# A change to a kernel

A Trainium2 kernel in raw Bass. Each change is traced through the code before it is run; then its result is given, and at the end why.

## The inputs

From the reference program:

~~~python
D_MODEL = 1024
BATCH = 1
SEQ = 1024
DEPTH = 2
MEM_LEN = 256
MIX_W = D_MODEL
GROUP_W = MIX_W // 4
N_FOX_HEADS = 4
N_SB_HEADS = 4
N_MLA_HEADS = 4
N_MEM_HEADS = 4
HEAD_DIM = GROUP_W // 4
MLA_Q_RANK = 256
MLA_KV_RANK = 128
MLA_NOPE = HEAD_DIM
MLA_ROPE = 32
MLA_V = GROUP_W // N_MLA_HEADS
ROPE_THETA = 10000.0
BLOCK_Q = 128
LN_EPS = 1e-5
RMS_EPS = 1e-6
FOX_FORGET_BIAS_INIT = 3.0
DEEPNORM_ALPHA = (2 * DEPTH) ** 0.25
DEEPNORM_BETA = (8 * DEPTH) ** -0.25
SPLIT_SIZES = (GROUP_W, GROUP_W, GROUP_W, N_FOX_HEADS,
               GROUP_W, GROUP_W, GROUP_W,
               MLA_Q_RANK, MLA_KV_RANK, MLA_ROPE,
               GROUP_W,
               MIX_W)
IN_COLS = sum(SPLIT_SIZES)
DEPTH_2 = 1
HEAD_DIM_2 = 64
ATTN_GROUPS = ((128, 1), (512, 4), (2048, 16))
ATTN_HEADS_PER_GROUP = 4
ATTN_HEADS = ATTN_HEADS_PER_GROUP * len(ATTN_GROUPS)
ATTN_WIDTH = ATTN_HEADS * HEAD_DIM_2
ATTN_OUT_WIDTH = ATTN_HEADS_PER_GROUP * HEAD_DIM_2
ATTN_BLOCK = 128
def setup_inputs(seed=0):
    out = dict(first_inputs(seed))
    for name, value in second_inputs(seed + 1).items():
        if name != "x":
            out[name + "_2"] = value
    return out
def setup_inputs(seed=0):
    import zlib
    import numpy as np
    out = dict(_drawn_inputs(seed))
    spreads = {}
    factors = {'mem': 3.482,
     'mem_ln_g': 8.0,
     'mem_ln_b': 8.0,
     'b_forget': 64.0,
     'mla_q_norm_g': 8.0,
     'w_mla_q_up': 3.08,
     'mla_kv_norm_g': 8.0,
     'w_mem_kv': 3.199,
     'norm_mix_post_2': 3.861,
     'norm_ffn_pre_2': 3.501,
     'norm_ffn_post_2': 4.11,
     'iclr_a0_2': 5.992,
     'k_k_2': 2.959,
     'k_a_2': 2.832,
     'gn_w_2': 3.976,
     'gn_b_2': 8.0}
    for name, (base, spread) in spreads.items():
        noise = np.random.default_rng([zlib.crc32(name.encode()), seed]).standard_normal(out[name].shape)
        drawn = base * np.exp(spread * noise) if base else spread * noise
        out[name] = __import__('jax').numpy.asarray(drawn.astype(out[name].dtype))
    for name, factor in factors.items():
        out[name] = (out[name] * factor).astype(out[name].dtype)
    return out
~~~

## The kernel

This version passes the check below. Parts that the changes do not touch are left out, as marked.

~~~python
from contextlib import ExitStack
import numpy as np
import concourse.bass as bass
from concourse import mybir
F32 = mybir.dt.float32
F32R = mybir.dt.float32r
I32 = mybir.dt.int32
ALU = mybir.AluOpType
ACT = mybir.ActivationFunctionType
AX = mybir.AxisListType
P = 128
D = 1024
S = 1024
KT = D // P
NT = S // P
# ... lines 16 to 24 left out
class Stage:
    def __init__(self, k, name):
# ... lines 27 to 29 left out
        self.before = k.stages[-1].sems if k.stages else []
        k.stages.append(self)
    def sem(self, what):
        s = self.scope.enter_context(self.k.nc.semaphore(f"{self.name}_{what}"))
        self.sems.append(s)
        return s
# ... lines 36 to 41 left out
def loop_edge(k, weights=()):
# ... lines 43 to 49 left out
    while k.stages:
# ... lines 51 to 54 left out
        self.psum = ctx.enter_context(nc.psum_tensor("banks", [P, 8, HALF], F32))
        self.stages = []
        ctx.enter_context(nc.allow_non_contiguous_dma(reason="vectors of gains are laid on the partitions"))
    def sem(self, name):
        return self.ctx.enter_context(self.nc.semaphore(name))
# ... lines 60 to 63 left out
    def over(self, name, shape, at, dt=F32R):
        return self.nc.alloc_sbuf_tensor_at(name, shape, dt, offset=at)
    def twofold(self, name, shape, ctx):
        at = self.next_place()
        value = self.sb(f"{name}_value", shape, ctx=ctx)
        return value, self.over(f"{name}_low", shape, at)
    def bank(self, b, n=HALF, p0=0, p1=P):
# ... lines 71 to 80 left out
        mm = nc.tensor.matmul(out, lhs, rhs, start=(i == 0), stop=(i == len(pairs) - 1))
# ... lines 82 to 101 left out
class SplitWeights:
    def __init__(self, k, high, two, prefix, sources, slots, ctx, more=None):
        self.more = more or {}
        self.k, self.high, self.two, self.src, self.slots = k, high, two, sources, slots
        self.loaded = [ctx.enter_context(k.nc.semaphore(f"{prefix}_loaded_{c}")) for c in range(len(sources))]
    def load(self, eng, c):
        eng.dma_start(self.two[self.slots[c]][0][:, :, 0:self.src[c].shape[-1]], self.src[c]).then_inc(self.loaded[c], 16)
        for at, src in self.more.get(c, ()):
# ... lines 110 to 116 left out
    def split(self, pool, chunks, rounded, done, used=None, first=0):
        nc = self.k.nc
        for n, c in enumerate(chunks):
# ... lines 120 to 130 left out
            last.then_inc(done, 1)
# ... lines 132 to 134 left out
def split_gemm(nc, out, pairs, first=True, last=True):
# ... lines 136 to 141 left out
def split_transpose_stage(k, name, src, high, low, scale=None, shift=None, store=None, prefetch=(), splits=(), w=None):
    value, low = low
    nc = k.nc
    st = Stage(k, name)
# ... lines 146 to 148 left out
    with nc.Block() as block:
        @block.sync
        def _(sp):
            st.clear_previous(sp)
            for c in prefetch:
# ... lines 154 to 168 left out
        def _(act):
            for g in range(2 * KT):
                c = g // 2
                act.wait_ge(turned, g + 1)
                if scale is None:
# ... lines 174 to 191 left out
class Condition:
    def __init__(self, k, a, number, weights, sums, rows):
        self.k, self.number, self.weights, self.sums = k, number, weights, sums
        self.bias = [rows[:, 256 * i:256 * (i + 1)] for i in range(2)]
        self.gain = [rows[:, 512 + 256 * i:768 + 256 * i] for i in range(2)]
# ... lines 197 to 201 left out
        part, at = divmod(self.column(j), D)
# ... lines 203 to 205 left out
        part, at = divmod(self.column(j), D)
        if part in POST_PART:
            return self.k.post_home[POST_PART[part]:POST_PART[part] + 1, at:at + 256]
        row = 8 * MOD_SLOT[part] + at // P
# ... lines 210 to 216 left out
    def loaded_rows(self, j):
        return 16 * sum(2 if self.gain_source(i) is not None else 1 for i in range(j % 2, j + 1, 2))
# ... lines 219 to 221 left out
        at = self.column(j)
        sp.dma_start(self.weights[j % 2], self.ada[:, :, at:at + 256]).then_inc(self.weights_here[j % 2], 16)
    def load_rows(self, sp, j):
        if j >= 2:
            sp.wait_ge(self.rows_away[j % 2], 16 * (j // 2))
        at = self.column(j)
        sp.dma_start(self.bias[j % 2], self.ada_b[0:1, at:at + 256]).then_inc(self.rows_here[j % 2], 16)
        gain = self.gain_source(j)
        if gain is not None:
# ... lines 231 to 294 left out
def project_stage(k, name, groups, w=None, loads=(), prefetch=(), tail=None, nbanks=8, first=0, tail_act=None,
# ... lines 296 to 299 left out
    st = Stage(k, name)
# ... lines 301 to 306 left out
    for g, (c, shape, pairs, who, _) in enumerate(groups):
        last_of[c] = g
        order[who].append(g)
    def region(g):
        p0, p1, n = groups[g][1]
        return k.psum[p0:p1, first + g % nbanks, 0:n]
    with nc.Block() as block:
        @block.sync
        def _(sp):
# ... lines 316 to 332 left out
            for c in prefetch:
# ... lines 334 to 341 left out
        def _(pe):
            seen = set()
            for g, (c, shape, pairs, who, _) in enumerate(groups):
                if c is not None and c not in seen:
# ... lines 346 to 350 left out
                if g >= nbanks:
                    former = groups[g - nbanks][3]
# ... lines 353 to 357 left out
            if quiet:
                g = len(groups) - nbanks
                pe.wait_ge(evac[groups[g][3]], order[groups[g][3]].index(g) + 1)
                hold_clock(k, k.psum[:, first + g % nbanks, 0:P], quiet)
        @block.vector
        def _(dve):
# ... lines 364 to 369 left out
            for i, g in enumerate(order["dve"]):
# ... lines 371 to 373 left out
                groups[g][4](region(g)).then_inc(evac["dve"], 1)
# ... lines 375 to 379 left out
        def _(act):
            if lead_act:
                lead_act(act)
            for i, g in enumerate(order["act"]):
# ... lines 384 to 386 left out
                groups[g][4](region(g)).then_inc(evac["act"], 1)
# ... lines 388 to 401 left out
def moving(nc, who, dst, scale=None):
    if scale is None:
# ... lines 404 to 407 left out
def transpose_stage(k, name, src, dst, channel_tiles, scale=None, shift=None, prefetch=(), w=None):
    nc = k.nc
    st = Stage(k, name)
# ... lines 411 to 413 left out
    with nc.Block() as block:
        @block.sync
        def _(sp):
            st.clear_previous(sp)
            for c in prefetch:
# ... lines 419 to 430 left out
        def _(dve):
            for g in range(1, n, 2):
# ... lines 433 to 435 left out
                if scale is None:
                    nc.vector.tensor_copy(out, k.bank(g % 8)).then_inc(evac["dve"], 1)
                else:
                    nc.vector.tensor_scalar(out, k.bank(g % 8), scale[:, c:c + 1],
                                            shift[:, c:c + 1] if shift is not None else 0.0,
                                            ALU.mult, ALU.add).then_inc(evac["dve"], 1)
        @block.scalar
        def _(act):
            for g in range(0, n, 2):
# ... lines 445 to 447 left out
                if scale is None:
                    nc.scalar.copy(out, k.bank(g % 8)).then_inc(evac["act"], 1)
                else:
                    nc.scalar.activation(out, k.bank(g % 8), ACT.Identity, scale=scale[:, c:c + 1],
                                         bias=shift[:, c:c + 1] if shift is not None else 0.0).then_inc(evac["act"], 1)
def stick_units():
    columns = {(p, half): [(p, half, b) for b in range(4 * half + 4)] for p in range(2) for half in range(2)}
# ... lines 455 to 457 left out
def stick_attention(k, name, qt, kt, values, out, z_bufs, sp_bufs, p_bufs, keep_bufs, w=None, splits=(), late=(), late_load=None):
    nc = k.nc
    st = Stage(k, name)
# ... lines 461 to 464 left out
    units = stick_units()
    N = len(units)
    first = [max(0, P * b - HALF * half) for p, half, b in units]
    diagonal = [b >= 4 * half for p, half, b in units]
    n_diagonal = [sum(diagonal[:u + 1]) for u in range(N)]
    half_rows = (slice(0, 64), slice(64, P))
    values_done, values_moved = st.sem("value_products_done"), st.sem("values_moved")
    faded_before = [sum(1 for x in units[:u + 1] if x[2]) for u in range(N)]
    def z(u):
        return logs(u)
    def logs(u, c0=None, c1=HALF):
        return k.psum[:, 2 * (u % 3):2 * (u % 3) + 2, first[u] if c0 is None else c0:c1]
    def part(bufs, u, c0=None, c1=HALF):
        return bufs[u % len(bufs)].rearrange("p (e n) -> p e n", e=2)[:, :, first[u] if c0 is None else c0:c1]
    def total(u):
        p, half, b = units[u]
        return out(p)[:, half * HALF + first[u]:(half + 1) * HALF]
    with nc.Block() as block:
# ... lines 483 to 488 left out
        def _(pe):
            def do_scores(u):
                if u >= 3:
                    pe.wait_ge(weights_ready, u - 2)
                p, half, b = units[u]
# ... lines 494 to 511 left out
            def do_sum(u):
                p, half, b = units[u]
# ... lines 514 to 537 left out
        def _(act):
# ... lines 539 to 549 left out
            def exponent(u):
                act.wait_ge(tails, u + 1)
                if diagonal[u]:
# ... lines 553 to 569 left out
        def _(dve):
            def softplus(u):
# ... lines 572 to 576 left out
                if diagonal[u]:
# ... lines 578 to 587 left out
            def add(u):
                acc = total(u)
                if units[u][2]:
# ... lines 591 to 604 left out
            for it in range(N + 2):
                if it == 0:
                    value_moves(0)
                if it < N:
                    softplus(it)
                if it == 1:
                    value_moves(2)
                if it >= 2:
                    add(it - 2)
                if it < N and diagonal[it]:
# ... lines 615 to 632 stand in the diff
    blocks = [sum(n for _, n in rows) for _, rows in units]
    pieces = [-(-2 * n // 4) for n in blocks]
    before = [sum(pieces[:u]) for u in range(N + 1)]
    first_col = [2 * sum(len(rows) for _, rows in units[:u]) for u in range(N)]
    half = (slice(0, 64), slice(64, P))
    low, total, inverse = k.rowmax, k.negmax, k.inverse_sum
    def rows_at(u):
        at, found = 0, []
        for i, (t, n) in enumerate(units[u][1]):
# ... lines 642 to 647 stand in the diff
    def slot(e, at, n):
        return k.psum[:, 2 * e:2 * e + 2, :].rearrange("p b n -> p (b n)")[:, at * P:(at + n) * P]
    def cols(buf, u, e, at, n):
        at += e * blocks[u]
        return buf[u % 2][:, at * P:(at + n) * P]
    with nc.Block() as block:
        @block.sync
        def _(sp):
            st.clear_previous(sp)
            if late and prefetch:
                sp.wait_ge(late_done, len(late))
            for c in prefetch:
# ... lines 660 to 665 stand in the diff
            def do_ahead(i):
                chunk, pairs, n, move = ahead[i]
                if i >= 4:
                    pe.wait_ge(ahead_moved, i - 3)
                    pe.wait_ge(w.loaded[chunk], 16)
                gemm(nc, k.bank(4 + i % 4, n), pairs).then_inc(ahead_done, 1)
            def do_scores(u):
# ... lines 673 to 695 stand in the diff
                    c = before[u] + j
                    if j == 0:
                        pe.wait_ge(scaled, 2 * u + 1)
                    if 4 * j + 4 > blocks[u]:
                        pe.wait_ge(scaled, 2 * u + 2)
                    if c >= 2:
                        pe.wait_ge(moved, c - 1)
                    for i in range(4 * j, min(4 * j + 4, n)):
                        mm = nc.tensor.transpose(k.psum[:, 4 + c % 2, i % 4 * P:(i % 4 + 1) * P],
                                                 weights[u % 2][:, i * P:(i + 1) * P], k.ident)
                    mm.then_inc(turned, 1)
            def do_sum(u):
                p = units[u][0]
# ... lines 709 to 713 left out
                for i, t, at, n in rows_at(u):
# ... lines 715 to 719 left out
            for it in range(N + 2):
                if it < N:
                    do_scores(it)
                if it == 0:
                    if late_weights is not None:
# ... lines 725 to 728 left out
                    for i in range(len(ahead)):
                        do_ahead(i)
                if it == 1 and ahead:
                    pe.wait_ge(ahead_moved, len(ahead))
# ... lines 733 to 745 left out
        def _(dve):
            step = Chain(st, dve, "dve_step")
            def row_max(u):
                p = units[u][0]
                for e in range(2):
                    dve.wait_ge(scores_done, 2 * u + e + 1)
                    if diagonal is not None:
                        for i, t, at, n in rows_at(u):
                            s = slot(e, at + n - 1, 1)
                            last = nc.vector.tensor_tensor(s, s, diagonal, ALU.add)
                        last.then_inc(masked, 1)
                        dve.wait_ge(masked, 2 * u + e + 1)
                    if bias is not None and u == p * len(pair_units):
                        dve.wait_ge(bias_here[2 * p + e], 16)
                    for i, t, at, n in rows_at(u):
                        s = slot(e, at, n)
                        if bias is not None:
# ... lines 763 to 767 left out
            def scale(u):
                for e in range(2):
                    dve.wait_ge(exp_done, 2 * u + e + 1)
                    n_rows = len(units[u][1])
                    step(nc.vector.reciprocal(column(inverse, u, e, 0, n_rows), column(total, u, e, 0, n_rows)))
                    for i, t, at, n in rows_at(u):
# ... lines 774 to 776 left out
            def out_move(u):
                p = units[u][0]
                dve.wait_ge(summed, u + 1)
                for i, t, at, n in rows_at(u):
# ... lines 781 to 789 left out
        def _(act):
            nc.scalar.preload_act_table_set("natural_log_exp_and_others")
            def exponent(u, e):
# ... lines 793 to 795 left out
                for i, t, at, n in rows_at(u):
                    last = nc.scalar.activation(cols(weights, u, e, at, n), slot(e, at, n), ACT.Exp, scale=-1.0,
# ... lines 798 to 806 left out
            for it in range(N + 1):
# ... lines 808 to 813 left out
                if it == 0:
# ... lines 815 to 817 left out
                    for i, (chunk, pairs, n, move_ahead) in enumerate(ahead):
                        act.wait_ge(ahead_done, i + 1)
                        move_ahead(k.bank(4 + i % 4, n)).then_inc(ahead_moved, 1)
# ... lines 821 to 824 left out
    half = 16
# ... lines 826 to 836 left out
    q, key = np.arange(P)[:, None], np.arange(P)[None, :]
# ... lines 838 to 843 left out
HEAD_SCALE = 0.125
# ... lines 845 to 847 left out
def common_tensors(k):
# ... lines 849 to 856 left out
    k.causal_add = k.consts[:, P:2 * P]
# ... lines 858 to 860 left out
    k.one = k.sb("one", [P, 1])
# ... lines 862 to 874 left out
    k.sb("before_blocks", [P, 8])
    k.two_base = k.next_place()
CHUNKS = range(20)
(C_FL, C_FQ, C_FK, C_FV, C_SQ, C_SK, C_SV, C_CQ, C_CKV, C_MQ, C_MK, C_MV, C_GATE, _, _, _, C_OUT, _, _, _) = CHUNKS
SLOT_OF = {C_FL: 4, C_FQ: 0, C_FK: 1, C_FV: 3, C_MQ: 0, C_MK: 1, C_MV: 5, C_OUT + 2: 2, C_OUT + 3: 3}
FORGET_COLS = 32
class Holder:
    pass
def first_block(k, a):
    nc = k.nc
# ... lines 885 to 893 stand in the diff
        one_mixed = k.over("first_mixed", [P, KT, S], k.x_at, F32)
        h_high = k.over("h_high", [P, KT, S], k.ht_at)
        two_at = k.next_place()
        two_value, two_low = k.twofold("second", [P, KT, S], own)
        two_mixed = k.over("second_mixed", [P, KT, S], two_at, F32)
        heads_at = k.next_place()
        qt = k.sb("queries", [P, 4, S], ctx=own)
        kt = k.sb("keys", [P, 4, S], ctx=own)
        mixed_high = k.over("mixed_high", [P, KT, S], heads_at)
        low_t = k.over("latents_channel_major", [P, 3, S], low_t_at, F32)
# ... lines 904 to 908 left out
        k.cum_home = nc.dram_tensor("forget_sums_waiting", (4, S), F32, kind="Internal").ap()
        small = k.sb("small_columns", [P, 16], ctx=own)
        def over_slot(i, high_at, two_at):
            shape = [P, KT, 256]
            w_high.append(k.over(f"weights_high_{i}", shape, high_at))
            w_two.append((k.over(f"weights_value_{i}", shape, two_at, F32), k.over(f"weights_low_{i}", shape, two_at)))
        over_slot(2, values_at, scratch_at)
        over_slot(3, scratch_at + 2 * S * 4, scratch_at + 4 * S * 4)
        forget_at = k.next_place()
        w_high.append(k.sb("weights_forget_high", [P, KT, FORGET_COLS], F32R, ctx=own))
# ... lines 919 to 931 stand in the diff
                return a[name][n].rearrange("(kt p) c -> p kt c", p=P)[:, :, c0:c1]
            def columns(name, start, count, rows=rows):
                return [rows(name, start + 256 * i, start + 256 * (i + 1)) for i in range(count)]
            b.W = SplitWeights(k, w_high, w_two, f"layer_{n}_w",
                               [rows("w_in", O_FL, O_FL + FORGET_COLS)] + columns("w_in", O_FQ, 3) + columns("w_in", O_SQ, 3)
                               + columns("w_in", O_CQ, 1) + [rows("w_in", O_CKV, O_KR + 32)] + columns("w_in", O_MQ, 1)
                               + columns("w_mem_kv", 0, 2) + columns("w_in", O_GATE, 4) + columns("w_out", 0, 4),
                               [SLOT_OF[c] if c in SLOT_OF else c % 2 for c in CHUNKS], k.ctx,
                               {C_CKV: [(160 + 32 * i, rows("w_in", O_KR, O_KR + 32)) for i in range(3)]})
            layers.append(b)
# ... lines 942 to 947 left out
def over_tokens(b, c, col, width, half):
    s = slice(half * HALF, (half + 1) * HALF)
    return [(b.W.parts(c, i, col, col + width), (b.h_high[:, i, s], b.h_low[:, i, s])) for i in range(KT)]
def over_columns(b, c, t, col, width, high=None, low=None):
    tok = slice(t * P, (t + 1) * P)
    high, low = (b.h_high, b.h_low) if high is None else (high, low)
    return [((high[:, i, tok], low[:, i, tok]), b.W.parts(c, i, col, col + width)) for i in range(KT)]
def vector_rows(a, rows):
    mu = a["shift_mu_2"][0].rearrange("(r c) -> r c", c=P)
    loads, at = [], 0
    for name in ("norm_mix_pre_2", "norm_ffn_pre_2", None, "decay_w0_2", "iclr_a0_2", "k_k_2", "k_a_2", "r_k_2", "gn_w_2", "gn_b_2"):
        if name is None:
            loads.append((rows[at:at + 24, :], mu[0:24, :]))
# ... lines 961 to 963 left out
        loads.append((rows[at:at + 8, :], src))
        at += 8
    loads.append((rows[96:98, :], mu[24:26, :]))
    return loads
def boundary(k, a, last, b):
    nc = k.nc
    st = Stage(k, f"edge_{b.number if b else DEPTH}")
# ... lines 971 to 991 left out
    if b:
        W = b.W
        for half in range(2):
            fox.append(("logit", half))
# ... lines 996 to 1005 left out
    mem = b is not None and last is None
# ... lines 1007 to 1022 left out
    def bank(g, n=HALF):
# ... lines 1024 to 1027 left out
        half, c, i = g // 16, g // 4 % 4, g % 4
# ... lines 1029 to 1040 left out
    with nc.Block() as block:
        @block.sync
        def _(sp):
            st.clear_previous(sp)
            if last:
# ... lines 1046 to 1049 left out
                if not b:
# ... lines 1051 to 1053 left out
                    for half in range(2):
# ... lines 1055 to 1059 left out
                        tiles = slice(4 * half, 4 * half + 4)
# ... lines 1061 to 1201 left out
        def _(dve):
# ... lines 1203 to 1217 left out
            def moments(half):
                tiles = slice(4 * half, 4 * half + 4)
# ... lines 1220 to 1223 left out
            def invert_root(half):
                tiles = slice(4 * half, 4 * half + 4)
# ... lines 1226 to 1233 left out
            def low(half, c):
                n = 8 * half + c
                s = slice(half * HALF, (half + 1) * HALF)
# ... lines 1237 to 1288 left out
            def mean_square(first, end):
                tiles = slice(first, end)
# ... lines 1291 to 1387 left out
        def _(act):
            def root(half):
                tiles = slice(4 * half, 4 * half + 4)
# ... lines 1391 to 1481 left out
def first_layer(k, a, b):
    nc = k.nc
    mixed, qt, kt, W = b.mixed, b.qt, b.kt, b.W
# ... lines 1485 to 1493 left out
    def paired(dst, c, first_tile, scale=None, engines=("act", "dve")):
        out = []
        for tile in range(2):
            for half in range(2):
                who = engines[half]
                out.append((c, (0, P, HALF), over_tokens(b, c, first_tile * P + tile * P, P, half), who,
# ... lines 1500 to 1507 left out
    pair_attention(k, "fox" + tag, (weight_bufs, turned_bufs), half_of(qt), half_keys(kt), own, pair_tile(0), CAUSAL_UNITS,
                   diagonal=k.causal_add, bias=mixed[:, 2:6, :], bias_here=b.forget_here, splits=(C_SQ, C_SK), w=W,
# ... lines 1510 to 1513 left out
    groups = paired(qt, C_SQ, 0, HEAD_SCALE, ("act", "act")) + paired(kt, C_SK, 0, None, ("act", "act"))
    for t in range(NT - 4):
        groups.append((C_SV, (0, P, 256), over_columns(b, C_SV, t, 0, 256), "act", moving(nc, "act", values[:, t, :])))
    project_stage(k, "sb_project" + tag, groups, W, loads=(C_SV,), splits=(C_SV,), prefetch=(C_CQ,),
# ... lines 1518 to 1524 left out
    def turned_part(p, e):
        h = 2 * p + e
        return slice(32 * h, 32 * h + 32), qt[:, 2, :], kt[:, 2, :]
    mem_queries = (qt[:, 3, :], kt[:, 3, :])
    def mem_query(tile, half):
        rows = mem_queries[tile][:, half * HALF:(half + 1) * HALF]
        return C_MQ, over_tokens(b, C_MQ, tile * P, P, half), HALF, moving(nc, "act", rows, -HEAD_SCALE)
    def mem_key(tile):
        pairs = [(W.value(C_MK)[:, i, tile * P:(tile + 1) * P], b.memt[:, i, :]) for i in range(KT)]
# ... lines 1534 to 1540 stand in the diff
    pair_attention(k, "mem" + tag, (weight_bufs, mem_turned_bufs), mem_half, half_keys(b.mem_keys), own, pair_tile(3), MEM_UNITS,
                   prefetch=(C_GATE + 1,), splits=(C_GATE, C_GATE + 1), w=W, late=mem_values, late_weights=C_MV, quiet=(0, 10))
    gate_stage(k, b, tag)
def low_rank_stages(k, a, b, tag, rider):
    nc, W, layer = k.nc, b.W, b.number
    qt, kt = b.qt, b.kt
    values = b.values
    low = kt[:].rearrange("p a s -> p (a s)")[:, 0:NT * RANKS].rearrange("p (t r) -> p t r", t=NT)
    with ExitStack() as own:
        low_t = b.low_t
# ... lines 1551 to 1555 left out
        sums = b.small[:, 0:16].rearrange("p (t two) -> p t two", two=2)
# ... lines 1557 to 1559 left out
        def lead_sp(sp):
# ... lines 1561 to 1563 left out
            for i in range(2):
                loads.append((up_q[:, i, 0:256].rearrange("p (h c) -> p h c", h=4), q_up[:, i, :, 0:64]))
                loads.append((up_q[:, i, 256:384].rearrange("p (h c) -> p h c", h=4), q_up[:, i, :, 64:96]))
                loads.append((up_kv[:, 256 * i:256 * i + 256].rearrange("p (h c) -> p h c", h=4), kv_up[:, :, 64 * i:64 * i + 64]))
# ... lines 1568 to 1573 left out
        groups = []
        for t in range(NT):
# ... lines 1576 to 1578 left out
            groups.append((C_CQ, (0, P, 256), over_columns(b, C_CQ, t, 0, 256), "act", keep))
        for t in range(NT):
# ... lines 1581 to 1583 left out
            groups.append((C_CKV, (0, P, P), over_columns(b, C_CKV, t, 0, P), "act", keep_kv))
        for half in range(2):
            groups.append((C_CKV, (0, P, HALF), over_tokens(b, C_CKV, P, P, half),
# ... lines 1587 to 1603 left out
        project_stage(k, "latent_project" + tag, groups, W, lead_sp=lead_sp, then_wait=[(arrived, 160)], nbanks=7, rider=rider,
# ... lines 1605 to 1609 left out
    st = Stage(k, "latent_heads" + tag)
# ... lines 1611 to 1715 left out
def gate_stage(k, b, tag):
    nc, W = k.nc, b.W
    mixed = b.mixed
    st = Stage(k, "gate" + tag)
# ... lines 1720 to 1722 left out
    with nc.Block() as block:
        @block.sync
        def _(sp):
# ... lines 1726 to 1728 left out
            for n in range(4):
                sp.wait_ge(products, 4 * (n + 1))
                W.load(sp, C_GATE + 2 + n)
        @block.tensor
        def _(pe):
            for g in range(n_groups):
# ... lines 1735 to 1739 left out
                gemm(nc, k.bank(g % 4), over_tokens(b, C_GATE + c, g // 2 % 2 * P, P, g % 2)).then_inc(products, 1)
            hold_clock(k, k.psum[:, 4, 0:P], 12)
        @block.gpsimd
        def _(pool):
            def used(c):
                if c < C_OUT + 2:
                    pool.wait_ge(products, 4 * (c - 2 - C_GATE + 1))
            W.split(pool, (C_OUT + 2, C_OUT + 3, C_GATE + 2, C_GATE + 3, C_OUT), rounded, split, used)
# ... lines 1748 to 1788 left out
    q, key = np.arange(P)[:, None], np.arange(P)[None, :]
# ... lines 1790 to 1793 left out
def constants_two():
# ... lines 1795 to 1799 left out
    for m in LEVELS:
        below = (a // (2 * m) == b // (2 * m)) & ((a // m) % 2 == 1) & ((b // m) % 2 == 0)
        cols.append(below | (a == b) if m > 1 else below)
# ... lines 1803 to 1808 left out
        self.sem, self.eng, self.n = st.sem(name), eng, 0
# ... lines 1810 to 1815 left out
    st = Stage(k, name)
# ... lines 1817 to 1907 left out
def window_attention(k, qk, vt, weights, turned_buf, parts, masks, oat, clear, w_in, early, late):
    nc = k.nc
    st = Stage(k, "window")
# ... lines 1911 to 1916 left out
    units = [(p, g, run) for p in range(2) for g in range(3) for run in range(2)]
    N = len(units)
    rows_of = [window_rows(g, run) for p, g, run in units]
    blocks = [sum(len(keys) for _, _, keys in r) for r in rows_of]
    pieces = [2 * n // 4 + (1 if 2 * n % 4 else 0) for n in blocks]
    before = [sum(pieces[:u]) for u in range(N + 1)]
    low, total, logs = (k.sb(f"window_{n}", [P, N, 2, 4], ctx=k.window_scope) for n in ("row_min", "row_sum", "row_log"))
    inverse = k.sb("window_row_inverse", [P, 2, 4], ctx=k.window_scope)
    half = (slice(0, 64), slice(64, P))
    outs = [parts[0:3], parts[6:8] + parts[2:3]]
    lses = [parts[3:6], parts[8:10] + parts[5:6]]
    def slot(e, at, n):
        return k.psum[:, 2 * e:2 * e + 2, :].rearrange("p b n -> p (b n)")[:, at * P:(at + n) * P]
# ... lines 1930 to 1936 left out
    with nc.Block() as block:
# ... lines 1938 to 1956 left out
        def _(pe):
            def do_scores(u):
                p, g, run = units[u]
                if u:
                    pe.wait_ge(exp_done, 2 * u)
                for i, (tile, at, keys) in enumerate(rows_of[u]):
                    for e in range(2):
                        mm = nc.tensor.matmul(slot(e, at, len(keys)), by_group(qk[half[e], query_tile(g, p), :], g, tile),
# ... lines 1965 to 1981 left out
            def do_sum(u):
                p, g, run = units[u]
# ... lines 1984 to 2027 left out
        def _(dve):
            step = Chain(st, dve, "dve_step")
            def row_max(u):
                p, g, run = units[u]
                for e in range(2):
                    dve.wait_ge(scores_done, 2 * u + e + 1)
                    for i, (tile, at, keys) in enumerate(rows_of[u]):
                        s = slot(e, at, len(keys))
# ... lines 2036 to 2047 left out
            def out_move(u):
                p, g, run = units[u]
# ... lines 2050 to 2091 left out
        def _(act):
            nc.scalar.preload_act_table_set("natural_log_exp_and_others")
            def exponent(u, e):
# ... lines 2095 to 2097 left out
                for i, (tile, at, keys) in enumerate(rows_of[u]):
                    last = nc.scalar.activation(cols(weights, u, e, at, len(keys)), slot(e, at, len(keys)), ACT.Exp, scale=-1.0,
# ... lines 2100 to 2111 left out
            def lse_move(u):
                p, g, run = units[u]
# ... lines 2114 to 2157 left out
class PairWeights:
# ... lines 2159 to 2170 left out
    def split(self, pool, n):
        s = n % 2
        pool.wait_ge(self.here[s], 16 * (n // 2 + 1))
        parts = [slice(i, i + 2) for i in range(0, KT, 2)]
# ... lines 2175 to 2181 left out
    def products(self, k, n, half):
        t = slice(half * HALF, (half + 1) * HALF)
# ... lines 2184 to 2196 left out
    two = [(k.over(f"window_weights_value_{i}", shape, at + 16 * kb * i + 8 * kb, F32),
            k.over(f"window_weights_low_{i}", shape, at + 16 * kb * i + 8 * kb)) for i in range(2)]
    columns = [256 * c for c in range(W_LOW)] + [O_LOW] + [256 * (W_LOW + g) for g in VALUE_ORDER]
    k.window_w = SplitWeights(k, high, two, "window_w", [w_in[:, :, c:c + 256] for c in columns],
                              [c % 2 for c in range(len(columns))], k.ctx)
def windows(k, a, w_in, mod, oat, scope):
# ... lines 2203 to 2215 left out
    more = k.sb("window_parts", [P, 2, S], ctx=scope)
# ... lines 2217 to 2220 left out
    W = k.window_w
# ... lines 2222 to 2229 left out
    parts.append(TWO_PI - sum(parts))
# ... lines 2231 to 2260 left out
    st = Stage(k, "window_project")
# ... lines 2262 to 2272 left out
    with nc.Block() as block:
# ... lines 2274 to 2304 left out
        def _(pe):
# ... lines 2306 to 2339 left out
            def values(n):
                group, t = divmod(n, NT)
                c, g = W_LOW + 1 + group, n_values + n
# ... lines 2343 to 2345 left out
                tok = slice(t * P, (t + 1) * P)
# ... lines 2347 to 2359 left out
        def _(act):
# ... lines 2361 to 2381 left out
            for n in range(WINDOW_GROUPS * NT - LATE_VALUES):
                group, t = divmod(n, NT)
                g = n_values + n
                act.wait_ge(products, g + 1)
                nc.scalar.copy(vt[:, VALUE_ORDER[group], t, :], k.bank(g % 4, 256)).then_inc(moved, 1)
# ... lines 2387 to 2439 left out
def rwkv_front_banks(groups):
    first = {j: 2 + 2 * i for i, j in enumerate(J_ORDER)}
    return [first[kind] + half if p == 0 and kind in first else (kind in J_ORDER and half) or (kind == "low_a") * 1
            for kind, half, p, _ in groups]
# ... lines 2444 to 2473 left out
class Turns:
    def __init__(self, places):
        self.at = {key: n for n, (*key, _) in enumerate(places) for key in [tuple(key)]}
        self.engine = [engine for *_, engine in places]
        self.count = {}
        seen = {"act": 0, "dve": 0}
        for n, engine in enumerate(self.engine):
# ... lines 2481 to 2484 left out
def rwkv(k, a, w_in, vec, oat, gates, scope):
# ... lines 2486 to 2527 left out
    st = Stage(k, "pairs")
# ... lines 2529 to 2535 left out
        st.sem(n) for n in ("kept", "growth_ready", "decay_ready", "key_norm_ready",
                            "state_ready", "y_root_ready"))
    lx_ready, inv_ready, cum_ready, t_ready, bonus_in, k_ready, key_scaled, a_ready, b_ready, ends_ready = (
        st.sem(n) for n in ("l_and_identity_ready", "first_inverse_ready", "logs_ready", "iclr_term_ready", "bonus_products_ready", "k_ready",
                            "key_scaled", "a_ready", "b_ready", "ends_ready"))
# ... lines 2541 to 2543 left out
        st.sem(n) for n in ("front_sums_rounded", "front_sums_split", "out_sums_rounded", "out_sums_split"))
# ... lines 2545 to 2550 left out
        n, bank = front_at(*key)
# ... lines 2552 to 2564 left out
    rows = (slice(0, 64), slice(64, 128))
# ... lines 2566 to 2576 left out
    with nc.Block() as block:
# ... lines 2578 to 2624 left out
        def _(pe):
# ... lines 2626 to 2638 left out
            def low_rank(p, half):
                s = slice(half * HALF, (half + 1) * HALF)
                if half == 0:
                    pe.wait_ge(low_here[p % 2], 32 * (p // 2 + 1))
                for r, kind in zip(rows, ("low_w", "low_a")):
# ... lines 2644 to 2656 left out
            def first_gates():
                pe.wait_ge(gates.split_done, 1)
                for g, (i, half) in enumerate(EARLY_GATES):
# ... lines 2660 to 2663 left out
                    t = slice(half * HALF, (half + 1) * HALF)
# ... lines 2665 to 2670 left out
            def by_head_ones(key, p, high, low):
                b = back_bank(key, p)
                for half in range(2):
                    s = slice(half * HALF, (half + 1) * HALF)
# ... lines 2675 to 2682 left out
            def wide(key, p, part, lhs, rhs, of_heads, to_heads):
                b = back_bank(key, p)
                for n, h in order[16 * part:16 * part + 16]:
                    src, dst = (h, n % 2) if of_heads else (n % 2, h)
                    o = n // 2 % 4 * P
                    mm = nc.tensor.matmul(k.psum[rows[dst], b + src, o:o + P], lhs(rows[src], n, h), rhs(rows[src], n, h),
                                          start=True, stop=True)
                mm.then_inc(back_done, 1)
            def crossed(key, p, lhs, rhs, of_heads):
                b = back_bank(key, p)
                for n, h in order:
                    src, dst = (h, n % 2) if of_heads else (n % 2, h)
                    o = n // 2 * CHUNK
                    mm = nc.tensor.matmul(k.psum[rows[dst], b + src, o:o + CHUNK], lhs(rows[src], n, h), rhs(rows[src], n, h),
                                          start=True, stop=True)
                mm.then_inc(back_done, 1)
            def straight(key, p, lhs, rhs):
                b = back_bank(key, p)
                for n in range(NCH):
                    for h in range(2):
                        mm = nc.tensor.matmul(k.psum[rows[h], b + n // 8, n % 8 * CHUNK:(n % 8 + 1) * CHUNK],
                                              lhs(rows[h], n, h), rhs(rows[h], n, h), start=True, stop=True)
# ... lines 2705 to 2709 left out
            def slot(x, q0, q1=None):
                if q1 is None:
                    return lambda r, n, h: x[r, at(n, h), q0, :]
                return lambda r, n, h: x[r, at(n, h), q0:q1, :].rearrange("p q c -> p (q c)")
# ... lines 2714 to 2733 left out
            def accumulate(b, n, pairs, first, last):
                for h, r, lhs, rhs in pairs:
                    mm = nc.tensor.matmul(k.psum[rows[h], b + n % 2, n // 2 * CHUNK:(n // 2 + 1) * CHUNK], lhs, rhs,
                                          start=first, stop=last, skip_group_check=True)
                return mm
            def by_token(n, lhs, rhs):
                r = rows[n % 2]
                return [(h, r, lhs(r, n, h), rhs(r, n, h)) for h in range(2)]
            def by_channel(n, lhs, rhs):
                return [(h, rows[h], lhs(rows[h], n, h), rhs(rows[h], n, h)) for h in range(2)]
            def pair(p, fill, fill_last):
# ... lines 2745 to 2768 left out
                for lev in range(1, 6):
# ... lines 2770 to 2774 left out
                    crossed(f"z{lev}", p, slot(lbx, 0), cut_at(inv), False)
                    if lev == 1:
                        wait_freed(pe, "lk1", p)
                        wait_freed(pe, "v_tok", p)
                        crossed("lkv", p, slot(lk, 0), cut_at(v_tok), False)
# ... lines 2780 to 2802 left out
                for i in range(2):
                    wait_freed(pe, f"wu{i}", p)
                    wide(f"gr{i}", p, i, slot(wu, 0), slot(lbx, 1, 3), False, True)
# ... lines 2806 to 2811 left out
                for n in range(NCH - 1):
                    mm = accumulate(sums, n, by_token(n, slot(lbx, 2), slot(wu, 1)), False, n == 0)
                mm.then_inc(state_done, 1)
                ys = back_bank("y", p)
                for n in range(NCH):
                    accumulate(ys, n, by_token(n, cut_at(v_tok), slot(lk, 1)), n < 2, False)
                for n in range(NCH):
                    mm = accumulate(ys, n, by_token(n, slot(wu, 1), slot(lbx, 1)), False, n == 0)
# ... lines 2820 to 2869 left out
        def _(dve):
# ... lines 2871 to 2880 left out
            def add_identity(x, p, done):
                nc.vector.tensor_tensor(x, x, k.eye64.unsqueeze(1).broadcast_to([P, NCH, CHUNK]), ALU.add).then_inc(done, 1)
# ... lines 2883 to 2905 left out
            def logs(p):
                front_freed(dve, "low_w", 1, p)
                for n in range(NCH):
                    s = slice(n * CHUNK, (n + 1) * CHUNK)
# ... lines 2910 to 2958 left out
            for it in range(-1, PAIRS + 1):
# ... lines 2960 to 3003 left out
                if is_back:
# ... lines 3005 to 3007 left out
                    for i in range(2):
                        b = wait_back(dve, f"gr{i}", p)
                        part = slice(8 * i, 8 * i + 8)
# ... lines 3011 to 3057 left out
        def _(act):
            step = Chain(st, act, "act_step")
            nc.scalar.copy(ones[:], k.head_ones).then_inc(front_rounded, 1)
            def move(key, p, dst, src=None):
                b = wait_back(act, key, p)
                nc.scalar.copy(dst, k.banks2(b) if src is None else src(b)).then_inc(back_free["act"], 1)
# ... lines 3064 to 3210 left out
class Gates:
    def __init__(self, k, w_in, oat_at, wr_at, merged_at):
# ... lines 3213 to 3226 left out
        places = (values[0], highs[0], values[1], oat_at)
        self.out = [k.over(f"mix_out_weights_{i}", [P, KT // 2, HALF], at, F32) for i, at in enumerate(places)]
        self.out_low = [k.over(f"mix_out_weights_low_{i}", [P, KT // 2, HALF], at) for i, at in enumerate(places)]
# ... lines 3230 to 3233 left out
    def slot(self, c):
        return 2 if c == 1 else c % 2
    def load(self, sp, c):
        for i, at in enumerate((O_GA, O_GR)):
            sp.dma_start(self.value[self.slot(c)][:, :, i, :], self.w_in[:, :, at + c * P:at + (c + 1) * P]).then_inc(self.here[c % 2], 16)
    def split(self, pool, c):
        nc, s = self.k.nc, self.slot(c)
# ... lines 3241 to 3248 left out
    def split_branch(self, pool, c, rounded, done):
        nc, s = self.k.nc, c % 2
        value = self.branch[s][:, 2:10, :]
        parts = [slice(i, i + 2) for i in range(0, KT, 2)]
# ... lines 3253 to 3258 left out
        last.then_inc(done, 1)
# ... lines 3260 to 3267 left out
def branches(k, a, post, post_at, oat, merged, gates, w_out):
    nc = k.nc
    wbr = a["w_branch_2"][0].rearrange("(kt p) c -> p kt c", p=P)
    st = Stage(k, "branches")
# ... lines 3272 to 3280 left out
    units = [(0, 0), (1, 0), (0, 1), (1, 1)] + [(c, half) for c in range(2, KT) for half in range(2)]
# ... lines 3282 to 3284 left out
    def done_with(c):
        return max(m for m, (chunk, _) in enumerate(units) if chunk == c) + 1
    with nc.Block() as block:
# ... lines 3288 to 3333 left out
        def _(pe):
            def gate(n):
# ... lines 3336 to 3342 left out
                for i in range(2):
                    mm = gemm(nc, k.bank(2 * (n % 4) + i), [((gates.high[gates.slot(c)][:, j, i, :], gates.low[gates.slot(c)][:, j, i, :]),
# ... lines 3345 to 3352 left out
            def of_attention(m):
                c, half = units[m]
# ... lines 3355 to 3358 left out
            def of_rwkv(m):
                c, half = units[m]
# ... lines 3361 to 3392 left out
        def _(act):
# ... lines 3394 to 3418 left out
            for m, (c, half) in enumerate(units[:-LATE_SPLITS]):
# ... lines 3420 to 3422 left out
        def _(dve):
# ... lines 3424 to 3428 left out
            for m, (c, half) in enumerate(units):
# ... lines 3430 to 3436 left out
                if 1 <= m <= len(units) - LATE_SPLITS:
                    dve.wait_ge(merged_rounded, m)
                    gates.subtract_rows(nc.vector, merged, *units[m - 1])
UP_ORDER = [(0, 0), (1, 0), (0, 1), (1, 1)] + [(tile, half) for tile in range(2, KT) for half in range(2)]
class FeedForward:
    def __init__(self, k, a, oat_at, ort_at, wr_at, merged_at):
# ... lines 3443 to 3449 left out
        self.w_high = [k.over(f"ffn_weights_high_{i}", [P, 4 * HALF], at) for i, at in enumerate((oat_at, wr_at))]
        places = (beyond, wr_at + 8 * kb)
        self.w_value = [k.over(f"ffn_weights_value_{i}", [P, 4 * HALF], at, F32) for i, at in enumerate(places)]
        self.w_low = [k.over(f"ffn_weights_low_{i}", [P, 4 * HALF], at) for i, at in enumerate(places)]
# ... lines 3454 to 3467 left out
    def weights(self, c, i, c0, c1):
        w = 256 if c < 4 else HALF
        return [part[:, i * w + c0:i * w + c1] for part in (self.w_high[c % 2], self.w_low[c % 2])]
    def up_product(self, g, i):
        tile, half = UP_ORDER[g]
        s = slice(half * HALF, (half + 1) * HALF)
        return self.weights(tile // 2, i, tile % 2 * P, tile % 2 * P + P), (self.h_high[:, i, s], self.h_low[:, i, s])
    def begin_up(self, g):
        split_gemm(self.k.nc, self.k.bank(g), [self.up_product(g, i) for i in range(KT - 1)], last=False)
    def split_chunk(self, pool, c, rounded, split, count):
        nc = self.k.nc
        high, value, low = self.w_high[c % 2], self.w_value[c % 2], self.w_low[c % 2]
        parts = [slice(i * 256, i * 256 + 256) for i in range(KT)]
# ... lines 3481 to 3487 left out
def mix_out(k, ffn, merged, gates, mod, post):
    nc = k.nc
    st = Stage(k, "mix_out")
# ... lines 3491 to 3511 left out
    with nc.Block() as block:
        @block.sync
        def _(sp):
            st.clear_previous(sp)
            ffn.load(sp, 0, 0)
            for half in range(2):
                sp.wait_ge(x_ready, 4 * half + 4)
                tiles = slice(4 * half, 4 * half + 4)
# ... lines 3520 to 3661 left out
def feed_forward(k, ffn, post, out):
# ... lines 3663 to 3666 left out
    w_high, loaded, weights, back = ffn.w_high, ffn.loaded, ffn.weights, ffn.back
    def ffn_part(part, which):
        first, last = which == "first", which == "last"
        st = Stage(k, f"ffn_part_{part}")
# ... lines 3671 to 3840 left out
~~~

## The check

Each version is built for the chip and then run in the instruction-level simulator with its race detector on. The run must end, and the outputs must be finite and agree with the reference within bounds. A version can fail by a data race, a semaphore race, a deadlock, NaN or inf, wrong values, a read of memory that it has not written, or a refusal by the build. The simulator fills memory that was never written with NaN and refuses most reads of bytes that still belong to an earlier tile.

## Change 1, to the kernel above

~~~diff
--- before.py
+++ after.py
@@ -615,18 +615,19 @@
                     mask_diagonal(it)
 CAUSAL_UNITS = (((7, 8),), ((6, 7),), ((5, 6), (1, 2)), ((4, 5), (0, 1)), ((3, 4), (2, 3)))
 MEM_UNITS = tuple(tuple((t, 2) for t in range(4 * i, 4 * i + 4)) for i in range(2))
+SWAPPED_FROM = 2
 def late_place(k, i):
     return k.psum[:, 6 + i // 2, i % 2 * 256:(i % 2 + 1) * 256]
 def pair_attention(k, name, bufs, q, key, value, out, pair_units, diagonal=None, bias=None, bias_here=(),
                    prefetch=(), w=None, splits=(), turned_part=None, late=(), late_weights=None, quiet=(0, 0),
-                   ahead=(), then_load=None):
+                   ahead=(), then_load=None, swapped=None):
     nc = k.nc
     st = Stage(k, name)
     names = ("scores_done", "masked", "max_ready", "exp_done", "scaled", "turned", "act_moved", "summed", "out_moved",
              "late_values_done", "late_values_moved")
     (scores_done, masked, max_ready, exp_done, scaled, turned, moved, summed, out_moved,
      late_done, late_moved) = (st.sem(n) for n in names)
-    ahead_done, ahead_moved = st.sem("ahead_done"), st.sem("ahead_moved")
+    ahead_done, ahead_moved, swapped_here = st.sem("ahead_done"), st.sem("ahead_moved"), st.sem("swapped_rows_here")
     weights, turned_buf = bufs
     units = [(p, rows) for p in range(2) for rows in pair_units]
     N = len(units)
@@ -642,6 +643,23 @@
             found.append((i, t, at, n))
             at += n
         return found
+    def pieces_of(u):
+        found = []
+        for i, t, at, n in rows_at(u):
+            done = 0
+            while done < n:
+                size = min(n - done, 4 - (at + done) % 4)
+                found.append((at + done, t, done, size))
+                done += size
+        return found
+    def by_banks(found, u):
+        groups = []
+        for piece in found:
+            if groups and u >= SWAPPED_FROM and len(groups[-1]) == 1 and groups[-1][0][0] // 4 != piece[0] // 4:
+                groups[-1].append(piece)
+            else:
+                groups.append([piece])
+        return groups
     def column(x, u, e, i, n=1):
         c = first_col[u] + e * len(units[u][1]) + i
         return x[:, c:c + n]
@@ -660,6 +678,10 @@
                 w.load(sp, c)
             if ahead:
                 sp.wait_ge(ahead_done, len(ahead))
+                for rows in half:
+                    other = half[1] if rows is half[0] else half[0]
+                    sp.dma_start(swapped[rows, :], turned_part(0, 0)[1][other, :]).then_inc(swapped_here, 16)
+                sp.wait_ge(swapped_here, 32)
                 w.load(sp, then_load)
         @block.tensor
         def _(pe):
@@ -673,23 +695,33 @@
                 p = units[u][0]
                 if u:
                     pe.wait_ge(exp_done, 2 * u)
-                for i, t, at, n in rows_at(u):
-                    done = 0
-                    while done < n:
-                        size = min(n - done, 4 - (at + done) % 4)
+                found = pieces_of(u)
+                if turned_part is None:
+                    for at, t, done, size in found:
                         for e in range(2):
-                            mm = nc.tensor.matmul(slot(e, at + done, size), q(p, e, t), key(p, e, done * P, (done + size) * P),
-                                                  start=True, stop=turned_part is None)
-                            if turned_part is None and i == len(units[u][1]) - 1 and done + size == n:
+                            mm = nc.tensor.matmul(slot(e, at, size), q(p, e, t), key(p, e, done * P, (done + size) * P),
+                                                  start=True, stop=True)
+                            if at == found[-1][0]:
                                 mm.then_inc(scores_done, 1)
-                        for e in range(2 if turned_part else 0):
+                    return
+                if u == SWAPPED_FROM:
+                    pe.wait_ge(swapped_here, 32)
+                for group in by_banks(found, u):
+                    for at, t, done, size in group:
+                        for e in range(2):
+                            nc.tensor.matmul(slot(e, at, size), q(p, e, t), key(p, e, done * P, (done + size) * P),
+                                             start=True, stop=False)
+                    for j, (at, t, done, size) in enumerate(group):
+                        for e in range(2):
                             rows, q_turned, key_turned = turned_part(p, e)
-                            mm = nc.tensor.matmul(slot(e, at + done, size), q_turned[rows, t * P:(t + 1) * P],
+                            if j:
+                                first = (rows.start + 64) % P
+                                rows, q_turned = slice(first, first + 32), swapped
+                            mm = nc.tensor.matmul(slot(e, at, size), q_turned[rows, t * P:(t + 1) * P],
                                                   key_turned[rows, done * P:(done + size) * P], start=False, stop=True,
                                                   tile_position=(rows.start, 0))
-                            if i == len(units[u][1]) - 1 and done + size == n:
+                            if at == found[-1][0]:
                                 mm.then_inc(scores_done, 1)
-                        done += size
             def do_turn(u):
                 n = 2 * blocks[u]
                 for j in range(pieces[u]):
@@ -885,9 +917,10 @@
     with ExitStack() as own:
         k.sb("before_mem", [P, 8], ctx=own)
         memt = k.sb("mem_channel_major", [P, KT, MEM], ctx=own)
-        w_high, w_two = [], []
+        w_high, w_two, places = [], [], []
         for i in range(2):
             low_t_at = k.next_place()
+            places.append(low_t_at)
             w_high.append(k.sb(f"weights_high_{i}", [P, KT, 256], F32R, ctx=own))
             w_two.append(k.twofold(f"weights_{i}", [P, KT, 256], own))
         one_value, one_low = k.x, k.over("first_low", [P, KT, S], k.x_at)
@@ -919,13 +952,14 @@
         w_two.append(k.twofold("weights_forget", [P, KT, FORGET_COLS], own))
         over_slot(5, low_t_at, low_t_at)
         mem_keys = k.over("mem_keys", [P, 2, MEM], forget_at, F32)
+        swapped_rows = k.over("rotary_rows_swapped", [P, S], places[0], F32)
         gate_sigmoids = k.over("gate_sigmoids", [P, KT, S], heads_at, F32)
         layers = []
         for n in range(DEPTH):
             b = Holder()
             b.number, b.memt, b.qt, b.kt, b.values, b.scratch, b.small, b.low_t = n, memt, qt, kt, values, scratch, small, low_t
             b.h_high, b.mixed_high, b.gate_sigmoids = h_high, mixed_high, gate_sigmoids
-            b.mem_keys = mem_keys
+            b.mem_keys, b.swapped_rows = mem_keys, swapped_rows
             b.x, b.mixed, b.mixed_low = (one_value, one_mixed, one_low) if n == 0 else (two_value, two_mixed, two_low)
             b.after, b.h_low = (two_value, two_low) if n == 0 else (one_value, one_low)
             def rows(name, c0, c1, n=n):
@@ -1534,7 +1568,8 @@
         return C_MK, pairs, MEM, moving(nc, "act", b.mem_keys[:, tile, :])
     ahead = [mem_query(tile, half) for tile in range(2) for half in range(2)] + [mem_key(tile) for tile in range(2)]
     pair_attention(k, "mla" + tag, (weight_bufs, turned_bufs), half_of(qt), half_keys(kt), own, pair_tile(2), CAUSAL_UNITS,
-                   diagonal=k.causal_add, prefetch=(C_MK, C_MV), w=W, turned_part=turned_part, ahead=ahead, then_load=C_GATE)
+                   diagonal=k.causal_add, prefetch=(C_MK, C_MV), w=W, turned_part=turned_part, ahead=ahead, then_load=C_GATE,
+                   swapped=b.swapped_rows)
     def mem_half(p, e, t):
         return mem_queries[p][64 * e:64 * e + 64, t * P:(t + 1) * P]
     mem_values = [([(b.memt[:, i, t * P:(t + 1) * P], W.value(C_MV)[:, i, :]) for i in range(KT)], values[:, t, :]) for t in range(2)]
~~~

### Trace

1. The diff, hunk by hunk.
   - Hunk 1 adds `SWAPPED_FROM = 2`, the argument `swapped=None`, and one semaphore `swapped_here` per pair stage.
   - Hunk 2 adds `pieces_of(u)` and `by_banks(found, u)`, both over columns of `slot`.
   - Hunk 3 adds two SP DMAs from `qt[:, 2, :]` into `swapped` and a wait of 32 before `w.load(sp, then_load)`.
   - Hunk 4 rewrites `do_scores`: PSUM banks 0 to 3, `scores_done`, a wait on `swapped_here`, operands from `swapped`.
   - Hunks 5 and 6 record `places` and lay `rotary_rows_swapped`, `[P, S]` F32, over `places[0]`.
   - Hunk 7 passes `b.swapped_rows` to the `mla` call only.

2. Pieces. `CAUSAL_UNITS` gives 8, 7, 8, 6 and 7 blocks.
   - Unit 0, (7,8): (0,7,0,4), (4,7,4,4).
   - Unit 1, (6,7): (0,6,0,4), (4,6,4,3).
   - Unit 2: (0,5,0,4), (4,5,4,2), (6,1,0,2).
   - Unit 3: (0,4,0,4), (4,4,4,1), (5,0,0,1).
   - Unit 4: (0,3,0,4), (4,2,0,3).
   - Units 5 to 9 repeat these with p = 1.
   No piece crosses a column multiple of 4, so each matmul writes at most 512 fp32 in one bank. Sizes match the old `min(n - done, 4 - (at + done) % 4)`.

3. Groups. For u = 0 and 1, every group has one piece. For u = 2: [(0..), (4..)], then [(6..)]. For u = 3: [0, 4], [5]. For u = 4 to 6 and 9: [0, 4]. For u = 7 and 8, as for 2 and 3. Can two accumulations now be open in one bank, so that the second `start=True` clears the first's bits? The Trainium skill's PSUM page says that clearing spans the whole 2 KiB bank for the written quadrants. A group joins only pieces with `groups[-1][0][0] // 4 != piece[0] // 4`. With e = 0 in banks 0, 1 and e = 1 in banks 2, 3, the four open groups hold four distinct banks. In unit 2, piece (6,...) clears bits in banks 1 and 3 only after the turned product of piece (4,...) was issued. Completed data stays. This closes.

4. `scores_done`. Is it raised twice per unit and in the order e = 0, e = 1? Starts `at` within a unit are distinct, so `at == found[-1][0]` holds for one piece. Its turned loop raises once for e = 0, then once for e = 1. Unit 0 gives 1, 2; unit 2 gives 5, 6; unit 9 gives 19, 20. DVE waits for `2 * u + e + 1`. In unit 4 the final piece is j = 1, so both j = 0 products precede it, and the TensorE page says matmuls complete in program order. On the path `turned_part is None`, the memory units have pieces at 0, 2, 4, 6 and raise at 6 for each e. That agrees too.

5. Rows of the swapped copy. `half` is (0:64, 64:128), so `swapped[0:64]` takes `qt[64:128, 2]` and `swapped[64:128]` takes `qt[0:64, 2]`. `turned_part` places head h = 2p + e at 32h. For j = 1, heads 0, 1, 2, 3 use starts 64, 96, 0, 32. Head 1 reads `swapped[96:128]`, which is `qt[32:64, 2]`: its own rows. Head 2 reads `swapped[0:32]`, which is `qt[64:96, 2]`: its own. The query side is right.

6. Key side. After `rows` is rebound, `key_turned[rows]` takes another block of `kt[:, 2, :]`: head 0 multiplies with block 2. Is that another head's key? The load map has `C_CKV: [(160 + 32 * i, rows("w_in", O_KR, O_KR + 32)) for i in range(3)]`, beside the base source ending at `O_KR + 32`. Columns 128 to 255 thus hold four copies of the same 32 rotary columns, and `over_tokens(b, C_CKV, P, P, half)` projects all of them onto 128 partitions. The rotary key is shared by the four heads. The rotation lines are left out, but the old code reads all four blocks, one per head, as that same shared key. The values agree.

7. Operand legality. Both operands start at `rows.start`, in {0, 32, 64, 96}, 32 rows high, and `tile_position=(rows.start, 0)` follows the rebound value. Output starts at partition 0. `swapped` is F32; `k.sb` is given `F32R` explicitly for the high weights and not for `queries`, which points to F32 for `qt`. The copy on SP then needs no cast.

8. Bytes under `swapped`. `places[0]` is taken before `weights_high_0`, which spans 256 × 8 × 4 = 8192 bytes per partition. The new view takes 1024 × 4 = 4096, so it stays inside, clear of `weights_0` and of `low_t_at`, which is `places[1]`. No space is added. Who else uses slot 0's high part in `mla`? `C_MQ` maps to slot 0 and the first four `ahead` products read its parts. SP issues the DMAs after `sp.wait_ge(ahead_done, len(ahead))`, that is 6, raised at completion of each of the six gemms. The reads are finished before the overwrite.

9. Other writers of those bytes. The `mla` call has no `splits`, so Pool does not round into the high part. `w.load(sp, then_load)` with `C_GATE` writes `two[0]`, beyond it. `C_MK` goes to slot 1's value and `C_MV` to slot 5 at `places[1]`. Could `weight_bufs` or `turned_bufs` lie there? Their lines are left out, but the fox stage uses both while `splits=(C_SQ, C_SK)` fills slot 0's high part. The same buffers cannot share it in a passing version. `C_GATE` is rounded into the high part only in the `mem` stage, whose block follows.

10. Source of the DMAs. `qt[:, 2, :]` was made in the earlier latent stage. Of `qt`, `mem_query` writes during `mla` `qt[:, 3, :]` only, a different range of each row. PE reads and DMA reads of row 2 may overlap harmlessly.

11. `swapped_here`. Two DMAs add 16 each and both waiters use 32, the full total; the DMA page warns about partial counts with two in flight, and no partial wait exists here. PE waits before the first read at u = 2. Units 3 to 9 follow on the same queue. Both of these DMAs are finished before the block ends, since SP itself waits. The semaphore belongs to `st.sem`, so it is cleared with the rest, and is idle at zero in fox and mem. The peak semaphore count cannot be formed from the printed lines; growth is one per pair stage.

12. Cycle of waits? PE runs `do_scores(0)`, then six `do_ahead` products at it = 0. The last two need `w.loaded[C_MK]` at 16, loaded by SP's prefetch before SP waits on `ahead_done`. ACT moves the banks and raises `ahead_moved`. PE goes through u = 1 without `swapped_here`, then stops at u = 2 until SP's DMAs land. SP needs only `ahead_done`, already at 6. No cycle.

13. Row tiles against banks. The PSUM page warns of different row tiles writing one bank at once. In unit 2, swapped head 0 writes bank 1 from rows 64 to 95 with 256 columns, and the next score for e = 0 writes bank 1 from rows 0 to 63. That score reuses rows 0 to 31, busy with the earlier 512-column product into bank 0, issued before and longer. For p = 1 the swapped products occupy rows 0 to 63 themselves, so the next e = 0 score must follow them. Inside a pair, the four turned products use four row tiles and four banks. The swapped products go to the banks whose scores were issued four matmuls before. The grouping increases the distance between a score and its turned product; no new close pair is visible.

14. Weighing. No fault follows from the printed lines. The riskiest access is the overwrite of `weights_high_0` by the row swap; `sp.wait_ge(ahead_done, len(ahead))` closes it against the earlier reads and `pe.wait_ge(swapped_here, 32)` against the later ones. The mismatched key rows close on the four copies of `O_KR`. What remains is unseen: the total of semaphores and the unprinted buffer places. The forecast is that the version passes.

Verdict before the run: it passes the check (chance of passing: 88 in 100).

### Result

The version failed with a data race.

~~~text
PsumBankConflict: PSUM bank conflict (core 0): PE WRITE(banks) and the earlier PE WRITE(banks) both use PSUM bank 1, partitions 0-31, and nothing orders them: the earlier instruction is PE instruction #2083 and engine PE is only synchronized with PE instructions through #2068. PSUM collision: two Tensor Engine matmuls from different row tiles (stationary operands at SBUF partitions 64 and 0, tiling mode 32x128) write the same PSUM bank quadrant (partitions 0-127 and 0-127) without ordering. The PE array runs different row tiles of one tiling mode concurrently; on trn2 this is NRT error 1004 (PSUM_COLLISION) at 4 or more fp32 columns per matmul and silently wrong sums at 1-2 columns.
Prior Instruction I-4796 :  PE Matmult out=[dt.float32@banks_set+512:[[4096, 128], [1, 256]]] in=[dt.float32@keys_set+264704:[[4096, 32], [1, 256]], dt.float32@rotary_rows_swapped_69_set+66176:[[1024, 32], [1, 128]]] start_tensor_calc=False stop_tensor_calc=True tile_size=(32, 128) tile_position=(64, 0) 
Current Instruction I-4800 :  PE Matmult out=[dt.float32@banks_set+768:[[4096, 128], [1, 256]]] in=[dt.float32@keys_set+2048:[[4096, 32], [1, 256]], dt.float32@queries_set+2176:[[4096, 32], [1, 128]]] start_tensor_calc=False stop_tensor_calc=True tile_size=(32, 128) tile_position=(0, 0)  update:S[mla_0_scores_done]++1
~~~

## Trying a fix

In unit 2 of `mla_0`, prior I-4796 is the j = 1 product of piece (4,5,4,2): offset 66176 is row 64, token column 640 of `swapped`, written at banks offset 512, bank 1. Current I-4800 is piece (6,1,0,2), alone in its group, so j = 0: queries row 0, offset 768, again bank 1. Both have tile size (32, 128). Between them only queue order holds, which does not separate row tiles 64 and 0. `if j:` picks the tile by place in the group, not by bank. Units 3, 7 and 8 repeat this for both e. Within one unit, each bank needs one turned row tile. Choosing by `at // 4` gives that in all of them; `exp_done` separates units. A wait between groups would also order the writes, but is unnecessary.

~~~diff
--- before.py
+++ after.py
@@ -712,8 +712,8 @@
                             nc.tensor.matmul(slot(e, at, size), q(p, e, t), key(p, e, done * P, (done + size) * P),
                                              start=True, stop=False)
-                    for j, (at, t, done, size) in enumerate(group):
+                    for at, t, done, size in group:
                         for e in range(2):
                             rows, q_turned, key_turned = turned_part(p, e)
-                            if j:
+                            if u >= SWAPPED_FROM and at // 4:
                                 first = (rows.start + 64) % P
                                 rows, q_turned = slice(first, first + 32), swapped
~~~

From unit 2 on, banks 0 and 2 take only original rows and banks 1 and 3 only swapped rows, so no two 32-row tiles share a bank within a unit. Pieces at 5 and 6 now read `swapped`, which holds every token, after the same wait. Operands, counts and space stay equal. The remaining risk is a fault later in the run, such as an unprinted buffer over the swapped rows, that the first message hid. A pass is likely. Chance of passing: 88 in 100.

The patched version passed the check.

The run confirms that the patch closes the reported pair, and no later fault showed in the check; the patched version was not run on a chip. The patch cures the fault, adds no wait and keeps the change's grouping. It gives up no part of the change. "Operands, counts and space stay equal" is false of operands: the pieces at 5 and 6 change their query buffer and row tile. "Banks 1 and 3 only swapped rows" holds for the turned products only: the scores still read original rows, in 64-row tiles, and write all four banks. The reported rule concerns row tiles of one tiling mode, and the check reported no score against a turned product.

## Why change 1 failed

The rule comes from the PSUM page: two matmuls from different row tiles of one tiling mode must not write one bank and quadrant unordered. Before the change, each head's turned products kept its own row tile through a whole unit, and the `exp_done` wait stood between units. The page measured error 1004 at 4 or more columns; whether this pair overlaps despite the score matmuls between them was not run.

The trace in hindsight. Step 13 went wrong. It raised the right rule, then tested the swapped product in bank 1 only against "the next score for e = 0", and ended "no new close pair is visible". The next turned product into bank 1 was never set beside it. Step 3 had already listed [(0..), (4..)], then [(6..)] for unit 2, and had put the pieces at 4 and 6 in the same banks, 1 and 3. Putting `if j:` beside those groups shows the mixed tiles, and for head 2 in units 7 and 8 the same mix in the other order, row 0 and then row 64. The step also argued from rows being busy and from distance in issue order, where the page asks software to synchronise different row tiles on one bank. Step 3's closure covers only the written-bits, and step 7 checks each tile position alone. Step 14 then ranked the SBUF overwrite as the riskiest access and left the row tiles out.

To carry over. When a change moves some matmuls to another row tile, list for each PSUM bank and quadrant every write of the same tiling mode, across group boundaries as well as inside a group. Where only queue order holds between such writes, they must all come from one row tile; writes from different row tiles need a wait or an explicit drain between them.
